# A change to a kernel

A Trainium2 kernel in raw Bass. Each change is traced through the code before it is run; then its result is given, and at the end why.

## The inputs

From the reference program:

~~~python
D_MODEL = 1024
BATCH = 1
SEQ = 512
DEPTH = 1
HEAD_DIM = 64
ATTN_SCALE = HEAD_DIM ** -0.5
QBLK = 128
A_HEADS = 8
A_LATENT = 128
IDX_HEADS = 8
IDX_DIM = 64
IDX_SCALE = (IDX_HEADS * IDX_DIM) ** -0.5
TOPK_MAX = 256
B_HEADS = 4
C_GROUPS = ((128, 1), (512, 4), (2048, 16))
C_HEADS_PER_GROUP = 4
C_HEADS = C_HEADS_PER_GROUP * len(C_GROUPS)
N_BUCKETS = 32
MAX_DISTANCE = 2048
N_BIAS_HEADS = A_HEADS + B_HEADS + C_HEADS
D_FF = -(-8 * D_MODEL // (3 * 256)) * 256
N_BRANCH = 3
IN_SPLITS = (A_HEADS * HEAD_DIM, A_LATENT, IDX_HEADS * IDX_DIM, IDX_DIM, IDX_HEADS,
             B_HEADS * 2 * HEAD_DIM, B_HEADS * 2 * HEAD_DIM, B_HEADS * 2 * HEAD_DIM,
             C_HEADS * HEAD_DIM, C_HEADS * HEAD_DIM, C_HEADS * HEAD_DIM,
             D_MODEL, D_MODEL, D_MODEL)
IN_WIDTH = sum(IN_SPLITS)
EPS = 1e-6
kernel_name = 'hybrid_dsa_diff_dilated_gated_block'
_drawn_inputs = setup_inputs
def setup_inputs(seed: int = 0) -> dict:
    key = jax.random.key(seed)
    ks = jax.random.split(key, 24)
    f32 = jnp.float32
    nrm = lambda k, shape, s: jax.random.normal(k, shape, f32) * s
    gain = lambda k, shape: 1.0 + 0.02 * jax.random.normal(k, shape, f32)
    L, D = DEPTH, D_MODEL
    return {
        'x': nrm(ks[0], (BATCH, SEQ, D), 1.0),
        'c': nrm(ks[1], (BATCH, D), 1.0),
        'w_ada': nrm(ks[2], (L, D, 6 * D), D ** -0.5),
        'b_ada': nrm(ks[3], (L, 6 * D), 0.02),
        'g_norm1': gain(ks[4], (L, D)),
        'w_in': nrm(ks[5], (L, D, IN_WIDTH), D ** -0.5),
        'w_uk': nrm(ks[6], (L, A_HEADS, HEAD_DIM, A_LATENT), HEAD_DIM ** -0.5),
        'w_uv': nrm(ks[7], (L, A_HEADS, A_LATENT, HEAD_DIM), A_LATENT ** -0.5),
        'g_kv': gain(ks[8], (L, A_LATENT)),
        'lam_q1': nrm(ks[9], (L, HEAD_DIM), 0.1),
        'lam_k1': nrm(ks[10], (L, HEAD_DIM), 0.1),
        'lam_q2': nrm(ks[11], (L, HEAD_DIM), 0.1),
        'lam_k2': nrm(ks[12], (L, HEAD_DIM), 0.1),
        'g_subln': gain(ks[13], (L, 2 * HEAD_DIM)),
        'w_branch_a': nrm(ks[14], (L, A_HEADS * HEAD_DIM, D), (A_HEADS * HEAD_DIM) ** -0.5),
        'w_branch_b': nrm(ks[15], (L, B_HEADS * 2 * HEAD_DIM, D), (B_HEADS * 2 * HEAD_DIM) ** -0.5),
        'w_branch_c': nrm(ks[16], (L, C_HEADS_PER_GROUP * HEAD_DIM, D), (C_HEADS_PER_GROUP * HEAD_DIM) ** -0.5),
        'w_out': nrm(ks[17], (L, D, D), D ** -0.5),
        'g_norm2': gain(ks[18], (L, D)),
        'w_gate_up': nrm(ks[19], (L, D, 2 * D_FF), D ** -0.5),
        'w_down': nrm(ks[20], (L, D_FF, D), D_FF ** -0.5),
        'rel_bias': nrm(ks[21], (N_BUCKETS, N_BIAS_HEADS), 0.5),
        'g_final': gain(ks[22], (D,)),
    }
def setup_inputs(seed=0):
    import zlib
    import numpy as np
    out = dict(_drawn_inputs(seed))
    spreads = {}
    factors = {'g_norm1': 4.097,
     'g_kv': 8.0,
     'lam_q1': 22.987,
     'lam_k1': 34.566,
     'lam_k2': 40.128,
     'g_subln': 28.778,
     'g_norm2': 4.641,
     'g_final': 8.138,
     'lam_q2': 8.0}
    for name, (base, spread) in spreads.items():
        noise = np.random.default_rng([zlib.crc32(name.encode()), seed]).standard_normal(out[name].shape)
        drawn = base * np.exp(spread * noise) if base else spread * noise
        out[name] = __import__('jax').numpy.asarray(drawn.astype(out[name].dtype))
    for name, factor in factors.items():
        out[name] = (out[name] * factor).astype(out[name].dtype)
    return out
~~~

## The kernel

This version passes the check below. Parts that the changes do not touch are left out, as marked.

~~~python
from contextlib import ExitStack
import concourse.bass as bass
from concourse import mybir
F32 = mybir.dt.float32
F32R = mybir.dt.float32r
ALU = mybir.AluOpType
ACT = mybir.ActivationFunctionType
P = 128
D = 1024
S = 512
KT = D // P
NBLK = S // P
DH = 64
A_H, B_H, C_H = 8, 4, 4
DFF = 2816
FT = DFF // P
CW = 256
TOPK = 128
EPS = 1e-6
ATTN_SCALE = DH ** -0.5
IDX_SCALE = (8 * 64) ** -0.5
LAM_INIT = 0.8 - 0.6
BIG = 1e30
UNSEEN = -3.0e38
TAKEN = -3.4e38
COL_AQ, COL_AKV, COL_IQ, COL_IKW = 0, 512, 640, 1152
COL_BQ, COL_BK, COL_BV = 1224, 1736, 2248
COL_CQ, COL_CK, COL_CV = 2760, 3528, 4296
COL_Z = 5064
W_AB, W_C0, W_C1 = 640, 384, 256
FL_AB = 0
FL_C0 = FL_AB + 12 * W_AB
FL_C1 = FL_C0 + 4 * W_C0
FL_C2 = FL_C1 + 4 * W_C1
FL_W = FL_C2 + 4 * W_C1
ROW_AB, ROW_C0, ROW_C1, ROW_C2, ROW_W = 0, 640, 1024, 1280, 1536
CH_A, CH_CQK, CH_CV, CH_BQK, CH_BV, CH_Z, CH_OUT, CH_GU, CH_DN, CH_END = 0, 6, 12, 14, 18, 20, 40, 43, 65, 77
TL_A, TL_CQK, TL_CV, TL_ATT = 0, 14, 26, 30
MIX_C1, MIX_A, MIX_B, N_MIX = 16, 32, 64, 80
N_STEP = 88
FIRST_KTS = (range(0, 5), range(5, 8))
# ... lines 42 to 48 stand in the diff
        return v - 2 if v % 2 else v - 3
    return min(v - 2, N_MIX - 1)
def multiplied_upto(v):
    if v < MIX_B:
        return v - 4 if v % 2 else v - 3
    return min(v - 3, N_MIX - 1)
def steps_begun_at(v):
    if v < MIX_B:
        return () if v % 2 else (v, v + 1)
    return (v,) if v < N_MIX else ()
def transposes_at(v):
    return range(max(transposed_upto(v - 1) + 1, 0), transposed_upto(v) + 1)
def products_at(v):
# ... lines 62 to 67 stand in the diff
    return v // 4 if v < MIX_A else v % 4
def width_of(v):
    if v < MIX_C1:
        return P if v < 4 else 2 * P
    if v < MIX_A:
        return 2 * P
    return P * (v % 4 + 1)
def index_steps(t):
    return range(4 * (t - 7), 4 * (t - 7) + 4) if t < 10 else range(12 + 3 * (t - 10), 15 + 3 * (t - 10))
def qlat_at(v):
    return {30: (0,), 34: (1,), 37: (2, 3), 45: (4, 5), 53: (6, 7)}.get(v, ())
def uv_after(p):
    return {37: 0, 41: 1, 45: 2, 50: 3, 54: 4, 58: 5, 62: 6, 64: 7}.get(p)
def ob_at(v):
    return (v - 73) // 4 if 73 <= v <= 85 and (v - 73) % 4 == 0 else None
def dense_at(v):
    if v < MIX_B + 2 and v % 2:
        return None
    if v < MIX_A:
        return ("bqk", v // 4), range(2 * (v % 4), 2 * (v % 4) + 4)
    n, part = divmod(v - MIX_A - 2, 4)
    if 0 <= n < 8:
        return ("bv", n), range(2 * part, 2 * part + 4)
    for n, v0 in enumerate(Z_STEPS):
        if v0 <= v < v0 + 3:
            return ("z", n), (range(0, 3), range(3, 6), range(6, 8))[v - v0]
    return None
def dense_ending_at(v):
    d = dense_at(v)
    return d[0] if d is not None and KT - 1 in d[1] else None
def chunk_starting_at(v):
# ... lines 99 to 105 stand in the diff
    for v in range(N_STEP):
        if len(qlat_at(v)) == 1:
            names.append(("qlat", qlat_at(v)[0]))
        if dense_at(v) is not None and 0 in dense_at(v)[1]:
            names.append(dense_at(v)[0])
        for p in products_at(v):
            if uv_after(p) is not None:
                names.append(("uv", uv_after(p)))
        if len(qlat_at(v)) == 2:
            names += [("qlat", h) for h in qlat_at(v)]
        if v in OC_STEPS:
            names.append(("oc", OC_STEPS.index(v)))
        if ob_at(v) is not None:
            names.append(("ob", ob_at(v)))
    return {n: TL_ATT + t for t, n in enumerate(names)}
ATT_TILE = attention_tiles()
TL_Z = TL_ATT + len(ATT_TILE)
TL_OUT = TL_Z + 42
def tile_z(g):
    return TL_Z + 6 + 12 * (g - 1) if g else TL_Z
def chunk_z(g):
    return CH_Z + 5 * g
TL_GU = TL_OUT
HW = D // 2
QW = HW // 2
DN_KTS = ((0, 4), (4, 8), (8, 12), (12, 16), (16, 20), (20, 22), (20, 22), (0, 4), (4, 8), (8, 12), (12, 16), (16, 20))
assert TL_Z % 2 == 0
def use(n, i=0, per=0):
    assert per % 2 == 0
    return n % 2, n // 2 + (per // 2) * i
def hybrid_block(nc, a, out):
    ctx = ExitStack()
    def place(name, at_kb, shape, dt=F32):
        return nc.alloc_sbuf_tensor_at(name, shape, dt, offset=16512 + int(at_kb * 1024))
    def sem(name):
        return ctx.enter_context(nc.semaphore(name))
    with ctx:
        h_hi = place("h_hi", 0, [P, KT, S], F32R)
        h_lo = place("h_lo", 16, [P, KT, S], F32R)
        w_raw = [place(f"w_raw{s}", 32 + 8 * s, [P, KT, CW]) for s in range(2)]
        w_hi = [place(f"w_hi{s}", 48 + 8 * s, [P, KT, CW], F32R) for s in range(2)]
        w_lo = [place(f"w_lo{s}", 64 + 8 * s, [P, KT, CW], F32R) for s in range(2)]
        ident = place("ident", 80, [P, P])
        ones = place("ones", 80.5, [P, P])
        gkv = place("gkv", 81, [P, P])
        cst = place("cst", 81.5, [P, 768])
        R = 84.5
        x_nat = place("x_nat", R + 33, [P, NBLK, D])
        junk = [place(f"junk{b}", R + 49 + 4 * b, [P, D]) for b in range(2)]
        prow = place("prow", R + 57, [P, P])
# ... lines 156 to 158 left out
        lamv = place("lamv", R + 71.5, [P, 4, DH])
        lamj = place("lamj", R + 73, [P, 2, DH])
# ... lines 161 to 178 left out
        bqk = place("bqk", R + 69, [P, 8, S])
# ... lines 180 to 200 left out
        w_uv = place("w_uv_sb", R + 121.25, [P, A_H, DH])
# ... lines 202 to 256 left out
        s_ps = [bank("s_ps0"), bank("s_ps1")]
# ... lines 258 to 260 left out
        query_ps = [tile_ps[0], tile_ps[1], s_ps[0], s_ps[1]]
# ... lines 262 to 264 left out
        first_ps = [t_ps[0], t_ps[1], s_ps[0], s_ps[1]]
# ... lines 266 to 339 left out
        tab_in = [sem("tab_in0"), sem("tab_in1")]
        scores_made = sem("scores_made")
# ... lines 342 to 397 left out
        def out_bank(b, half_):
            return [[s_ps[0], s_ps[1], o_ps[0], o_ps[1]], [t_ps[1], tile_ps[0], tile_ps[1], s_ps[0]]][half_][b]
        def xt_bank(kt):
            return [s_ps[0], s_ps[1], t_ps[0], t_ps[1]][kt % 4]
        def product_bank(t):
            n = t - TL_Z
            return {0: s_ps[0], 1: s_ps[1], 4: t_ps[0], 5: t_ps[1]}.get(n, tile_ps[t % 2])
# ... lines 405 to 407 left out
        def nl_of(k):
            if k < MIX_B:
                return nl[k % NL_RING], (k - NL_RING if k >= NL_RING else None)
            j = k - MIX_B
# ... lines 412 to 414 left out
            return b, (MIX_B - 7 + j if j < 7 else mix_of(k - NLB_RING))
        def table_of(v):
# ... lines 417 to 419 left out
            if v < MIX_A:
# ... lines 421 to 423 left out
        def cols(c0, n):
            return w_in[:, c0:c0 + n].rearrange("(k p) n -> p k n", p=P)
        @block.sync
        def _(sp):
            n_loaded = [0, 0]
            def load(n, parts):
# ... lines 430 to 432 left out
                for kt, c0, src in parts:
                    sp.dma_start(w_raw[s][:, 0:kt, c0:c0 + src.shape[2]], src).then_inc(w_loaded[s], 16)
# ... lines 435 to 454 left out
            with sp.Fori(0, 3) as i:
                for j, c0 in enumerate((COL_CQ, COL_CK)):
                    s, k = use(CH_CQK + j, i, 2)
                    sp.wait_ge(w_split[s], k)
                    sp.dma_start(w_raw[s][:], w_in[:, bass.ds(c0 + i * CW, CW)].rearrange("(k p) n -> p k n", p=P)) \
# ... lines 460 to 475 left out
            with sp.Fori(0, 2) as i:
                for j, c0 in enumerate((COL_BQ, COL_BK)):
                    s, k = use(CH_BQK + j, i, 2)
                    sp.wait_ge(w_split[s], k)
                    sp.dma_start(w_raw[s][:], w_in[:, bass.ds(c0 + i * CW, CW)].rearrange("(k p) n -> p k n", p=P)) \
# ... lines 481 to 484 left out
            for n in range(A_H + B_H):
                if n < 2:
                    sp.wait_ge(shifted, MIX_C1)
                elif n - 2 < A_H:
                    sp.wait_ge(shifted, MIX_A + 4 * (n - 1))
                else:
                    sp.wait_ge(shifted, MIX_B + 8 * (n - 1 - A_H))
# ... lines 492 to 572 left out
        def _(pool):
# ... lines 574 to 599 left out
            for j, n in enumerate(("lam_q1", "lam_k1", "lam_q2", "lam_k2")):
                pool.dma_start(lamv[:, j, :], a[n].to_broadcast([P, DH])).then_inc(small_in, 16)
            pool.dma_start(gkv[:], a["g_kv"].to_broadcast([P, P])).then_inc(small_in, 16)
            pool.wait_ge(brow_out, 3)
            for r0, n, c0, w, f0 in ((0, 12, ROW_AB, W_AB, FL_AB), (12, 4, ROW_C0, W_C0, FL_C0),
                                     (16, 4, ROW_C1, W_C1, FL_C1), (20, 4, ROW_C2, W_C1, FL_C2)):
                pool.dma_start(row_dram[0, f0:f0 + n * w].rearrange("(n w) -> n w", w=w), brow[r0:r0 + n, c0:c0 + w]) \
# ... lines 607 to 613 left out
            def mask_table(v):
                h, i = divmod(v - MIX_A, 4)
# ... lines 616 to 621 left out
                pool.wait_ge(shifted, max(v - 1, MIX_A))
                pool.tensor_tensor(tm[v % 2][:, 0:w], table_of(v), score[:, off:off + w], ALU.add) \
                    .then_inc(masked, 1)
            for v in range(MIX_A - 1, MIX_B + 16 + 1):
                if MIX_A <= v + 1 < MIX_B:
                    mask_table(v + 1)
                if MIX_A <= v - 1 < MIX_B:
                    pool.wait_ge(recip_made, v - MIX_A)
                    b = nl_of(v - 1)[0][:, 0:width_of(v - 1)]
                    pool.tensor_scalar(b, b, recip[:, v - 1:v], 1.0, ALU.mult, ALU.mult).then_inc(normed, 1)
                if MIX_B <= v - 1 < N_MIX:
                    k = subs_of(v - 1)[1]
                    pool.wait_ge(recip_made, v - MIX_A)
# ... lines 635 to 671 left out
        def _(pe):
# ... lines 673 to 676 left out
            def tile_start(t, i=0, per=0):
# ... lines 678 to 680 left out
                elif t >= 2:
# ... lines 682 to 713 left out
            pe.transpose(s_ps[0][:, 0:81], prow[0:81, :], ident[0:81, 0:81]).then_inc(pe0, 1)
            pe.wait_ge(oh_in, 32)
            for j in range(3):
                pe.matmul([t_ps[0], t_ps[1], s_ps[1]][j][0:24, :], relb[:, :], onehot[:, j * S:(j + 1) * S],
# ... lines 718 to 818 left out
            def index_scores(n):
# ... lines 820 to 822 left out
                ps = [s_ps[0], s_ps[1], t_ps[0], t_ps[1]][n % 4]
                pe.matmul(ps[:, 0:P * (i + 1)], iq_split[:, h, i * P:(i + 1) * P],
                          ik_hi[:, 0:P * (i + 1)], start=True, stop=False)
                pe.matmul(ps[:, 0:P * (i + 1)], iq_split[:, h, i * P:(i + 1) * P],
# ... lines 827 to 830 left out
            for r in range(NBLK):
                mm = pe.transpose(o_ps[0][:, 8 * r:8 * r + 8], iw_T[64:72, r * P:(r + 1) * P], ident[64:72, 64:72])
            mm.then_inc(akv_t, 1)
            wait_tile_out(pe, 4)
            for r in range(NBLK):
                mm = pe.transpose(o_ps[1][:, r * P:(r + 1) * P], akv_T[:, r * P:(r + 1) * P], ident[:])
            mm.then_inc(akv_t, 1)
            for t in (7, 8, 9):
                if t == 8:
                    s = chunk_ready(4)
                for q, n in enumerate(index_steps(t)):
                    project(s, t, h_hi, h_lo, straight[2 * q:2 * q + 2], t % 2 * P, first=q == 0, last=q == 3)
                    index_scores(n)
            s = chunk_ready(5)
            for r in range(NBLK):
                b = tile_start(10 + r)
                for q, n in enumerate(index_steps(10 + r)):
                    for kt in (range(0, 3), range(3, 6), range(6, 8))[q]:
                        hh, hl = h_hi[:, kt, r * P:(r + 1) * P], h_lo[:, kt, r * P:(r + 1) * P]
                        pe.matmul(tile_ps[b][:, 0:CW], hh, w_hi[s][:, kt, :], start=kt == 0, stop=False)
                        pe.matmul(tile_ps[b][:, 0:CW], hh, w_lo[s][:, kt, :], start=False, stop=False)
                        mm = pe.matmul(tile_ps[b][:, 0:CW], hl, w_hi[s][:, kt, :], start=False, stop=kt == KT - 1)
                    if q == 2:
                        mm.then_inc(tile_made[b], 1)
                    index_scores(n)
            pe.wait_ge(kv_norm, 1)
            for r in range(NBLK):
                mm = pe.transpose(o_ps[1][:, r * P:(r + 1) * P], kv_nat[:, r, :], ident[:])
            mm.then_inc(kvt_made, 1)
            with pe.Fori(0, 3) as i:
                for j in range(2):
                    project_two(CH_CQK + j, TL_CQK + 2 * j, i, 2, 4)
            def turn_values(m):
                wait_tile_out(pe, TL_CV + m)
                if m >= 2:
                    pe.wait_ge(cv_copied, m - 1)
                for r in range(NBLK):
                    mm = pe.transpose(t_ps[m % 2][:, r * P:(r + 1) * P], pt[m % 2][:, r * P:(r + 1) * P], ident[:])
                mm.then_inc(cv_turned, 1)
            s = chunk_ready(12)
            for m in range(2):
                project(s, TL_CV + m, h_hi, h_lo, straight, m * P)
            s = chunk_ready(13)
            project(s, TL_CV + 2, h_hi, h_lo, straight, 0)
            turn_values(0)
            turn_values(1)
            project(s, TL_CV + 3, h_hi, h_lo, straight, P)
            turn_values(2)
            def near(t, h):
                return cqk[DH * (h % 2):DH * (h % 2) + DH, t + h // 2, :]
# ... lines 881 to 887 stand in the diff
                    h = v % 4
                    mm = pe.matmul(ps[:, 0:w], near(0, h)[:, i * P:(i + 1) * P],
                                   near(6, h)[:, (i + 1) * P - w:(i + 1) * P], start=True, stop=True)
                elif v < MIX_A:
                    h, r = v % 4, (v - MIX_C1) // 4
                    for g in range(2):
                        mm = pe.matmul(ps[:, g * P:(g + 1) * P], near(2 + 2 * g, h)[:, r * P:(r + 1) * P],
                                       near(8 + 2 * g, h)[:, r * P:(r + 1) * P], start=True, stop=True)
                elif v < MIX_B:
                    h = (v - MIX_A) // 4
                    if i == 0:
                        wait_tile_out(pe, ATT_TILE["qlat", h])
# ... lines 900 to 906 stand in the diff
                if v < MIX_A:
                    pe.wait_ge(exped, v + 1)
                elif v < MIX_B:
                    pe.wait_ge(normed, v - MIX_A + 1)
                else:
                    pe.wait_ge(mixed, v - MIX_B + 1)
                if v >= 2:
                    pe.wait_ge(pt_ready, v - 1)
                src = nl_of(subs_of(v)[0])[0]
                for j in range(width_of(v) // P):
                    mm = pe.transpose(t_ps[v % 2][:, j * P:(j + 1) * P], src[:, j * P:(j + 1) * P], ident[:])
                mm.then_inc(transposed, 1)
            def times_values(v):
                if v == MIX_B:
                    wait_tile_out(pe, ATT_TILE["bv", 6])
                    wait_tile_out(pe, ATT_TILE["bv", 7])
                pe.wait_ge(pt_ready, v + 1)
                g = v // 4
                if v % 4 == 0 and g >= 2:
                    if v < MIX_A + 8:
                        pe.wait_ge(o_read[g % 2], g // 2)
                    elif v < MIX_B + 8:
                        pe.wait_ge(olat_in, g - 2 - MIX_A // 4 + 1)
                    else:
                        pe.wait_ge(ob_scaled, g - 2 - MIX_B // 4 + 1)
                o, p_t, nj = o_ps[g % 2], pt[v % 2], width_of(v) // P
                for j in range(nj):
                    p_j, flags = p_t[:, j * P:(j + 1) * P], dict(start=j == 0, stop=j == nj - 1)
                    if v < MIX_C1:
                        h, i = v % 4, v // 4
                        mm = pe.matmul(o[:, h * DH:(h + 1) * DH], p_j, cv[:, i + 1 - nj + j, h * DH:(h + 1) * DH],
                                       **flags)
                    elif v < MIX_A:
                        h, r = v % 4, (v - MIX_C1) // 4
                        c0 = CW * (1 + j) + h * DH
                        mm = pe.matmul(o[:, h * DH:(h + 1) * DH], p_j, cv[:, r, c0:c0 + DH], **flags)
                    elif v < MIX_B:
                        i = v % 4
                        mm = pe.matmul(o[:, i * P:(i + 1) * P], kv_nat[:, j, :], p_j, **flags)
                    else:
                        h, i = (v - MIX_B) // 4, v % 4
                        mm = pe.matmul(o[:, i * P:(i + 1) * P], p_j, bv[:, j, h * P:(h + 1) * P], **flags)
                if v % 4 == 3:
                    mm.then_inc(o_made[g % 2], 1)
                else:
                    mm.then_inc(pt_used, 1)
            def latent_queries(h):
                b = tile_start(ATT_TILE["qlat", h])
                if h == 0:
                    pe.wait_ge(wu_in, 32)
                d0 = DH * (h % 2)
                pe.matmul(tile_ps[b][:], w_uk[d0:d0 + DH, h // 2, :], aq_T[d0:d0 + DH, h // 2, :],
                          start=True, stop=True).then_inc(tile_made[b], 1)
            def up_values(h):
                b = tile_start(ATT_TILE["uv", h])
                pe.wait_ge(olat_in, h + 1)
                pe.matmul(tile_ps[b][0:DH, :], w_uv[:, h, :], olat[:], start=True, stop=True) \
                    .then_inc(tile_made[b], 1)
            def transpose_c(t):
                b = tile_start(ATT_TILE["oc", t])
                pe.wait_ge(oc_mixed, NBLK)
                for r in range(NBLK):
                    mm = pe.transpose(tile_ps[b][:, r * P:(r + 1) * P], o_near[:, r, t * P:(t + 1) * P], ident[:])
                mm.then_inc(tile_made[b], 1)
            def transpose_b(h):
                b = tile_start(ATT_TILE["ob", h])
                pe.wait_ge(ob_scaled, h + 1)
                for r in range(NBLK):
                    mm = pe.transpose(tile_ps[b][:, r * P:(r + 1) * P], olat[:, r * P:(r + 1) * P], ident[:])
                mm.then_inc(tile_made[b], 1)
            def project_z(v):
                if chunk_starting_at(v) is not None:
                    chunk_ready(chunk_starting_at(v))
                (_, n), kts = dense_at(v)
                project((CH_Z + n // 2) % 2, ATT_TILE["z", n], h_hi, h_lo, [(k, k) for k in kts], n % 2 * P,
                        first=0 in kts, last=KT - 1 in kts)
            def project_b(v):
                if chunk_starting_at(v) is not None:
                    chunk_ready(chunk_starting_at(v))
                (kind, n), kts = dense_at(v)
                t = ATT_TILE[kind, n]
                if kind == "bqk":
                    project((CH_BQK + n // 2) % 2, t, h_hi, h_lo, [(k, k) for k in kts], n % 2 * P,
                            first=0 in kts, last=KT - 1 in kts)
                    return
                s, r = (CH_BV + n // 4) % 2, n % 4
                b = tile_start(t) if 0 in kts else t % 2
                for kt in kts:
                    hh, hl = h_hi[:, kt, r * P:(r + 1) * P], h_lo[:, kt, r * P:(r + 1) * P]
                    pe.matmul(tile_ps[b][:, 0:CW], hh, w_hi[s][:, kt, :], start=kt == 0, stop=False)
                    pe.matmul(tile_ps[b][:, 0:CW], hh, w_lo[s][:, kt, :], start=False, stop=False)
                    mm = pe.matmul(tile_ps[b][:, 0:CW], hl, w_hi[s][:, kt, :], start=False, stop=kt == KT - 1)
                if KT - 1 in kts:
                    mm.then_inc(tile_made[b], 1)
            pe.wait_ge(idx_relu, 24)
            pe.wait_ge(kv_ready, 1)
            for v in range(N_STEP):
                if len(qlat_at(v)) == 1:
                    latent_queries(qlat_at(v)[0])
# ... lines 1006 to 1014 stand in the diff
                    else:
                        project_b(v)
                if v == 0:
                    turn_values(3)
                for p in products_at(v):
                    if uv_after(p) is not None:
                        up_values(uv_after(p))
                for t in transposes_at(v):
                    if t < 2:
                        pe.wait_ge(cv_copied, 3 + t)
                    transpose_probs(t)
                for p in products_at(v):
                    times_values(p)
                if len(qlat_at(v)) == 2:
                    for h in qlat_at(v):
                        latent_queries(h)
                if v in OC_STEPS:
                    transpose_c(OC_STEPS.index(v))
                if ob_at(v) is not None:
                    transpose_b(ob_at(v))
            four, of_c = straight[0:4], [(4, 0), (5, 1)]
            s = chunk_ready(chunk_z(0) + 3)
            for m in (1, 0):
                project(s, TL_Z + m, oa_hi, oa_lo, four, m * P, bank=product_bank(TL_Z + m))
            wait_tile_out(pe, ATT_TILE["ob", 2])
            wait_tile_out(pe, ATT_TILE["ob", 3])
            s = chunk_ready(chunk_z(0) + 4)
            for m in (1, 0):
                project(s, TL_Z + 2 + m, ob_hi, ob_lo, four, m * P)
            for m in (1, 0):
                project(s, TL_Z + 4 + m, oc_hi, oc_lo, of_c, m * P, bank=product_bank(TL_Z + 4 + m))
            for g in range(1, 4):
                ch, tl = chunk_z(g), tile_z(g)
                project_two(ch + 0, tl + 0)
                project_two(ch + 1, tl + 2, x=(oa_hi, oa_lo), kts=four)
                project_two(ch + 2, tl + 4)
                project_two(ch + 3, tl + 6)
                project_two(ch + 4, tl + 8, x=(ob_hi, ob_lo), kts=four)
                pe.wait_ge(ada2_added, 8 * g)
                if g == 1:
                    gate_row(ada2_sum, s_ps)
                else:
                    mod_columns(ada2_sum, 8, 8 + 8 * g)
                project_two(ch + 4, tl + 10, x=(oc_hi, oc_lo), kts=of_c)
            def turned(kt, c0, n):
                return first_ps[kt // 2][:, kt % 2 * 2 * P + c0:kt % 2 * 2 * P + c0 + n]
            def turn_normed(b):
                if b == 0:
                    pe.wait_ge(out_read, NBLK)
                if b == 2:
# ... lines 1065 to 1175 left out
        def _(act):
            def make_hi(n, t_before, i=0, per=0, tper=0, used=None, kt=KT, wide=0, part=False, n_cols=CW):
# ... lines 1178 to 1181 left out
                elif t_before is not None:
# ... lines 1183 to 1189 left out
            def evacuate(t, dst, scale=1.0, i=0, per=0, width=S, parts=P):
                wait_tile_made(act, t, i, per)
                b = t % 2
                nc.scalar.activation(dst, tile_ps[b][0:parts, 0:width], ACT.Copy, scale=scale) \
                    .then_inc(tile_out[b], 1)
            act.wait_ge(cols_ready, 1)
            act.activation(c_exp, c_col, ACT.Exp, scale=-1.0).then_inc(c_exp_made, 1)
            for b in range(NBLK):
# ... lines 1198 to 1200 left out
                act.activation(junk[b % 2][:], x_nat[:, b, :], ACT.Square, scale=D ** -0.5,
                               accum_out=ms_x[:, b:b + 1]).then_inc(x_sq, 1)
            for j, ps in enumerate((t_ps[0], t_ps[1], s_ps[1])):
                act.wait_ge(pe0, j + 2)
                act.activation(brow[:, j * S:(j + 1) * S], ps[0:24, :], ACT.Copy).then_inc(brow_out, 1)
            act.wait_ge(pow_out, 1)
            for b in range(2):
                act.activation(x_nat[:, b, :], x_nat[:, b, :], ACT.Copy, scale=rs_x[:, b:b + 1]).then_inc(x_scaled, 1)
# ... lines 1209 to 1211 left out
            def hidden_hi(kt):
                act.activation(h_hi[:, kt, :], x_T[:, kt, :], ACT.Identity, bias=shift1[:, kt:kt + 1],
                               scale=amp1[:, kt:kt + 1]).then_inc(h_hi_made, 1)
# ... lines 1215 to 1233 left out
            def query_hi(t):
                wait_tile_made(act, t)
                act.activation(iq_split[0:DH, 2 * t, :], query_ps[t][0:DH, :], ACT.Copy)
                act.activation(iq_split[DH:P, 2 * t + 1, :], query_ps[t][DH:P, :], ACT.Copy).then_inc(iq_hi_made, 1)
# ... lines 1238 to 1244 left out
            act.activation(ik_hi[0:DH, :], key_ps[1][0:DH, :], ACT.Copy)
            act.activation(ik_hi[DH:P, :], key_ps[1][0:DH, :], ACT.Copy)
            act.activation(iw_T[64:72, :], key_ps[1][64:72, :], ACT.Copy, scale=IDX_SCALE).then_inc(ik_hi_made, 1)
            make_hi(4, 5)
            def index_relu(n):
# ... lines 1250 to 1253 left out
                act.activation(relu_t[n % 4][:, 0:w], [s_ps[0], s_ps[1], t_ps[0], t_ps[1]][n % 4][:, 0:w], ACT.Relu) \
# ... lines 1255 to 1264 left out
            for b in range(NBLK):
                blk = slice(b * P, (b + 1) * P)
                act.activation(junk[0][:, blk], o_ps[1][:, blk], ACT.Square, scale=P ** -0.5,
# ... lines 1268 to 1275 left out
            def evacuate_residues(t, dst, scale=1.0):
                wait_tile_made(act, t)
                nc.scalar.activation(dst.rearrange("p (r t) -> p r t", r=4),
                                     tile_ps[t % 2][:].rearrange("p (t r) -> p r t", r=4), ACT.Copy, scale=scale) \
                    .then_inc(tile_out[t % 2], 1)
            for i in range(3):
                for j, scale in enumerate((-ATTN_SCALE, 1.0)):
                    make_hi(CH_CQK + 2 * i + j + 1, TL_CQK + 4 * i + 2 * j - 1)
                    for m in range(2):
                        t, dst = TL_CQK + 4 * i + 2 * j + m, cqk[:, 2 * i + 6 * j + m, :]
                        if i == 0:
                            evacuate(t, dst, scale)
                        else:
                            evacuate_residues(t, dst, scale)
# ... lines 1290 to 1304 left out
            def exponentials(k):
                act.wait_ge(shifted, k + 1)
                b = nl_of(k)[0][:, 0:width_of(mix_of(k))]
                act.activation(b, b, ACT.Exp, bias=negmax[:, k:k + 1], scale=-1.0,
# ... lines 1309 to 1319 left out
            def split_hi(name, dst, parts=P, scale=1.0):
                t = ATT_TILE[name]
                wait_tile_made(act, t)
                act.activation(dst, tile_ps[t % 2][0:parts, :], ACT.Copy, scale=scale).then_inc(att_hi, 1)
            for v in range(N_STEP):
                if v and dense_ending_at(v - 1) is not None:
                    kind, n = dense_ending_at(v - 1)
                    if kind == "bqk":
                        evacuate(ATT_TILE["bqk", n], bqk[:, n // 2 // 2 * 2 + n // 2 % 2 * 4 + n % 2, :],
                                 1.0 if n // 2 % 2 else -ATTN_SCALE)
                    elif kind == "bv":
                        evacuate(ATT_TILE["bv", n], bv[:, n % 4, n // 4 * CW:(n // 4 + 1) * CW], width=CW)
                for u in steps_begun_at(v):
                    for k in subs_of(u):
# ... lines 1334 to 1336 left out
                if v and chunk_starting_at(v - 1) is not None:
                    n = chunk_starting_at(v - 1)
                    before = {14: TL_CV + 3, 18: ATT_TILE["bqk", 7], 19: ATT_TILE["bv", 3], 20: ATT_TILE["bv", 7],
# ... lines 1340 to 1353 left out
                for p in products_at(v):
                    if uv_after(p) is not None:
                        h = uv_after(p)
                        d0 = DH * (h % 2)
                        split_hi(("uv", h), oa_hi[d0:d0 + DH, h // 2, :], DH)
                if chunk_starting_at(v) in (18, 19):
                    n = chunk_starting_at(v) + 1
                    make_hi(n, ATT_TILE["bqk", 7] if n == 19 else ATT_TILE["bv", 3], kt=4, part=True)
# ... lines 1362 to 1365 left out
                for p in products_at(v):
                    if MIX_A <= p < MIX_B and p % 4 == 3:
                        g = p // 4
                        act.wait_ge(o_made[g % 2], g // 2 + 1)
                        if p > MIX_A + 3:
                            wait_tile_made(act, ATT_TILE["uv", (p - MIX_A) // 4 - 1])
                        act.activation(olat[:], o_ps[g % 2][:], ACT.Copy).then_inc(olat_in, 1)
                    if MIX_B <= p and p % 4 == 3:
                        g, h = p // 4, (p - MIX_B) // 4
# ... lines 1375 to 1377 left out
                        for i in range(NBLK):
                            act.activation(junk_b[:, i * P:(i + 1) * P], o_ps[g % 2][:, i * P:(i + 1) * P], ACT.Square,
                                           scale=P ** -0.5, accum_out=ms_b[:, 4 * h + i:4 * h + i + 1]) \
# ... lines 1381 to 1387 left out
                if ob_at(v) is not None:
                    split_hi(("ob", ob_at(v)), ob_hi[:, ob_at(v), :], scale=g_sub_s)
# ... lines 1390 to 1419 left out
            def square_half(b, h, made, first, done, junk_of):
# ... lines 1421 to 1423 left out
                elif h:
                    act.wait_ge(first, b + 3)
                act.activation(junk_of[b % 2][:], x1[:, b, h * HW:(h + 1) * HW], ACT.Square, scale=D ** -0.5,
# ... lines 1427 to 1435 left out
            def scale_first(b):
# ... lines 1437 to 1439 left out
                act.activation(xn[b % 2][:, 0:HW], x1[:, b, 0:HW], ACT.Copy, scale=rs_n[:, b:b + 1])                     .then_inc(xn_made[0], 1)
            def normed_hi(p, kts):
                act.wait_ge(xn_turned, 2 * p + 2)
                for kt in kts:
                    act.activation(h_hi[:, kt, 2 * P * p:2 * P * (p + 1)],
                                   first_ps[kt // 2][:, kt % 2 * 2 * P:(kt % 2 + 1) * 2 * P], ACT.Identity,
                                   bias=shift2[:, kt:kt + 1], scale=amp2[:, kt:kt + 1]).then_inc(h2_hi_made, 1)
# ... lines 1447 to 1481 left out
            for c in range(1, 12):
                if c == 1:
                    used = None
                elif c == 7:
# ... lines 1486 to 1492 left out
            for b in range(NBLK):
                if b < NBLK - 1:
                    square_half(b, 1, x2_made, half2_sq, x2_sq, sq2_junk)
                else:
                    for q in range(2):
                        act.wait_ge(x2_made, NBLK + q)
                        act.wait_ge(x2_sq, NBLK - 2 + q)
                        act.activation(sq2_junk[1 - q][:, 0:QW], x1[:, b, HW + q * QW:HW + (q + 1) * QW], ACT.Square,
                                       scale=D ** -0.5, accum_out=ms_q if q else ms_n[:, b:b + 1]).then_inc(x2_sq, 1)
                act.wait_ge(rstd2, b + 1)
                act.wait_ge(x2_scaled, b + 1)
                act.activation(o_nat[:, b, 0:HW], x1[:, b, 0:HW], ACT.Copy, scale=rs_n[:, b:b + 1]) \
# ... lines 1505 to 1508 left out
        def _(dve):
# ... lines 1510 to 1526 left out
            dve.tensor_copy(pcol, s_ps[0][:, 0:81]).then_inc(cols_ready, 1)
# ... lines 1528 to 1550 left out
            def amplitude(q):
                dve.wait_ge(mod1_made, q + 1)
                k0, n = FIRST_KTS[q][0], len(FIRST_KTS[q])
                for g in range(2):
                    c0 = 8 * g + k0
                    ins = dve.tensor_tensor(mod[:, c0:c0 + n], [sum_ps, last_ps][q][g][:, 0:n, 0], b_ada[:, c0:c0 + n], ALU.add)
# ... lines 1557 to 1591 left out
            for j in range(2):
                ins = dve.tensor_tensor_reduce(out=lamj[:, j, :], in0=lamv[:, 2 * j, :], in1=lamv[:, 2 * j + 1, :],
                                               scale=1.0, scalar=0.0, op0=ALU.mult, op1=ALU.add,
# ... lines 1595 to 1600 left out
            def query_lo(t):
                dve.wait_ge(iq_hi_made, t + 1)
                for h, (d0, d1) in ((2 * t, (0, DH)), (2 * t + 1, (DH, 0))):
                    ins = dve.tensor_tensor(iq_split[d1:d1 + DH, h, :], query_ps[t][d0:d0 + DH, :],
                                            iq_split[d0:d0 + DH, h, :].bitcast(F32), ALU.subtract)
# ... lines 1606 to 1611 left out
            for d1 in (0, DH):
                ins = dve.tensor_tensor(ik_lo[d1:d1 + DH, :], key_ps[1][0:DH, :], ik_hi[0:DH, :].bitcast(F32),
# ... lines 1614 to 1620 left out
            def index_add(n):
                h, i = n // 3, n % 3 + 1
                c0, w = blocks[i]
                acc = score[:, c0:c0 + w]
# ... lines 1625 to 1634 left out
                if n == 12:
                    dve.wait_ge(kv_sq, NBLK)
                    dve.tensor_scalar(ms_kv, ms_kv, EPS, None, ALU.add).then_inc(pow_in, 1)
                if n == 13:
                    make_lo(6)
                if n == 17:
                    dve.wait_ge(pow_out, 2)
                    for b in range(NBLK):
                        ins = dve.scalar_tensor_tensor(out=kv_nat[:, b, :], in0=o_ps[1][:, b * P:(b + 1) * P],
                                                       scalar=rs_kv[:, b:b + 1], in1=gkv[:], op0=ALU.mult,
                                                       op1=ALU.mult)
                    ins.then_inc(kv_norm, 1)
            dve.wait_ge(idx_added, 24)
            def select_keys(group, done, n_ops, i=0, per=0):
                n = done
                before = {}
                for _ in range(4):
                    for blk in group:
                        c0, w = blocks[blk]
                        if blk in before:
                            dve.wait_ge(topk_seq, before[blk] + per * i)
                            if per:
                                dve.sem_inc(topk_step, 1)
                        dve.max(top8[:, 8 * blk - 8:8 * blk], score[:, c0:c0 + w]).then_inc(topk_seq, 1)
                        n += 1
                        before[blk] = n
                    for blk in group:
                        c0, w = blocks[blk]
                        dve.wait_ge(topk_seq, before[blk] + per * i)
                        if per:
                            dve.sem_inc(topk_step, 1)
                        dve.match_replace(out=score[:, c0:c0 + w], in_to_replace=top8[:, 8 * blk - 8:8 * blk],
                                          in_values=score[:, c0:c0 + w], imm_value=TAKEN).then_inc(topk_seq, 1)
                        n += 1
                        before[blk] = n
                assert n == done + n_ops
                dve.wait_ge(topk_seq, n + per * i)
            dve.wait_ge(kvt_made, 1)
            dve.tensor_copy(kv_T[:], o_ps[1][:]).then_inc(kv_ready, 1)
            assert TOPK == 8 * 4 * (3 + 1)
            with dve.Fori(0, 3) as i:
                make_lo(CH_CQK + 1, i, 2)
                select_keys((1, 2), 0, 16, i, 24)
                make_lo(CH_CQK + 2, i, 2)
                select_keys((3,), 16, 8, i, 24)
            make_lo(13)
            select_keys((1, 2), 72, 16)
            make_lo(14)
            select_keys((3,), 88, 8)
            dve.tensor_scalar(score[:], score[:], (TAKEN + UNSEEN) / 2, BIG, ALU.is_gt, ALU.mult) \
                .then_inc(mask_ready, 1)
            def shift(k):
                v = mix_of(k)
                w = width_of(v)
                dve.wait_ge(scores_made, k + 1)
                if k == 0:
                    dve.wait_ge(tab_near_in, 16)
                if k == MIX_C1:
                    dve.wait_ge(tab_far_in, 32)
                table = table_of(v)
                if MIX_A <= v < MIX_B:
                    h, i = divmod(v - MIX_A, 4)
                    if i:
                        dve.wait_ge(masked, 3 * h + i)
                        table = tm[v % 2][:, 0:w]
                    else:
                        dve.wait_ge(tab_in[h % 2], 16 * (h // 2 + 1))
                elif v >= MIX_B and v % 4 == 0:
                    h = (v - MIX_B) // 4 + A_H
                    dve.wait_ge(tab_in[h % 2], 16 * (h // 2 + 1))
# ... lines 1705 to 1711 stand in the diff
                t = ATT_TILE[name]
                dve.wait_ge(att_hi, n + 1)
                src = tile_ps[t % 2][0:parts, :]
                if scale is None:
                    dve.tensor_tensor(dst, src, hi.bitcast(F32), ALU.subtract).then_inc(tile_out[t % 2], 1)
                else:
                    dve.scalar_tensor_tensor(out=dst, in0=src, scalar=scale, in1=hi.bitcast(F32), op0=ALU.mult,
                                             op1=ALU.subtract).then_inc(tile_out[t % 2], 1)
            def reciprocal(u):
                if MIX_A <= u < MIX_B:
                    dve.wait_ge(exped, u + 1)
                    dve.reciprocal(recip[:, u:u + 1], expsum[:, u:u + 1]).then_inc(recip_made, 1)
            n_split = 0
            for v in range(N_STEP):
                for u in steps_begun_at(v):
                    shift(subs_of(u)[0])
                if v % 2:
                    for u in (v - 1, v):
                        reciprocal(u)
                if v < MIX_B and lo_at(v) is not None:
                    make_lo(lo_at(v))
                if MIX_B <= v - 1 < N_MIX:
                    k0, k1 = subs_of(v - 1)
                    dve.wait_ge(exped, k1 + 1)
                    dve.reciprocal(recip[:, k0:k1 + 1], expsum[:, k0:k1 + 1]).then_inc(recip_made, 1)
                if MIX_B <= v < N_MIX:
                    shift(subs_of(v)[1])
                if MIX_B <= v - 1 < N_MIX:
                    k0, k1 = subs_of(v - 1)
                    w = width_of(v - 1)
                    dve.wait_ge(normed, v - MIX_A)
                    b0, b1 = nl_of(k0)[0][:, 0:w], nl_of(k1)[0][:, 0:w]
                    dve.scalar_tensor_tensor(out=b0, in0=b0, scalar=recip[:, k0:k0 + 1], in1=b1, op0=ALU.mult,
                                             op1=ALU.add).then_inc(mixed, 1)
                if v >= MIX_B and lo_at(v) is not None:
                    make_lo(lo_at(v), kt=4 if lo_at(v) == chunk_z(0) + 3 else KT)
                for p in products_at(v):
                    if uv_after(p) is not None:
                        h = uv_after(p)
                        d0 = DH * (h % 2)
                        split_lo(n_split, ("uv", h), oa_lo[d0:d0 + DH, h // 2, :], oa_hi[d0:d0 + DH, h // 2, :], DH)
                        n_split += 1
                for p in products_at(v):
                    if p < MIX_A and p % 4 == 3:
                        g = p // 4
                        dve.wait_ge(o_made[g % 2], g // 2 + 1)
                        dst = o_near[:, g, :] if g < 4 else o_far[:, g - 4, 0:CW]
                        dve.tensor_copy(dst, o_ps[g % 2][:, 0:CW]).then_inc(o_read[g % 2], 1)
                        if g == 7:
                            dve.wait_ge(exped, MIX_A)
# ... lines 1762 to 1786 left out
                if 45 <= v < 45 + NBLK:
                    b = v - 45
                    for g, o in enumerate((o_near[:, b, :], o_far[:, b, 0:CW])):
                        o_h = o.rearrange("p (h e) -> p h e", e=DH)
                        w_h = c_wgt[:, 16 * g + 4 * b:16 * g + 4 * b + 4].unsqueeze(2).to_broadcast([P, 4, DH])
# ... lines 1792 to 1801 left out
                if v >= 72 and (v - 72) % 4 == 0 and h < B_H:
                    g = MIX_B // 4 + h
# ... lines 1804 to 1816 left out
                if ob_at(v) is not None:
                    h = ob_at(v)
                    split_lo(n_split, ("ob", h), ob_lo[:, h, :], ob_hi[:, h, :], scale=g_sub_s)
# ... lines 1820 to 1866 left out
            for g in range(1, 4):
                ch, tl = chunk_z(g), tile_z(g)
                make_lo(ch + 1, kt=4)
                if g == 2:
                    dve.wait_ge(gate1_in, 16)
                    dve.wait_ge(mod_made, 1)
                    for j in range(2):
                        ins = dve.tensor_tensor(gate1_row[:, j * HW:(j + 1) * HW], s_ps[j][:],
# ... lines 1875 to 2009 left out
def bias_onehot():
# ... lines 2011 to 2018 left out
    def fill(c0, dist, seen, step=1):
        for j, (d, ok) in enumerate(zip(dist, seen)):
            hot[bucket(d * step) if ok else 32, c0 + j] = -1.0 if ok else BIG
# ... lines 2022 to 2044 left out
~~~

## The check

Each version is built for the chip and then run in the instruction-level simulator with its race detector on. The run must end, and the outputs must be finite and agree with the reference within bounds. A version can fail by a data race, a semaphore race, a deadlock, NaN or inf, wrong values, a read of memory that it has not written, or a refusal by the build. The simulator fills memory that was never written with NaN and refuses most reads of bytes that still belong to an earlier tile.

## Change 1, to the kernel above

~~~diff
--- before.py
+++ after.py
@@ -42,7 +42,7 @@
 SUM_W = 100
 N_DIRECT = (2, 1)
 OC_STEPS = (51, 57)
-Z_STEPS = (66, 69, 72, 76, 80, 84)
+Z_STEPS = (66, 70, 74, 78, 81, 84)
 NL_RING, NLB_RING = 4, 7
 def transposed_upto(v):
     if v < MIX_B:
@@ -62,6 +62,8 @@
     return range(max(multiplied_upto(v - 1) + 1, 0), multiplied_upto(v) + 1)
 def subs_of(v):
     return [v] if v < MIX_B else [MIX_B + 2 * (v - MIX_B), MIX_B + 2 * (v - MIX_B) + 1]
+def shares_bank(v):
+    return v >= MIX_B and v % 4 == 1
 def mix_of(k):
     return k if k < MIX_B else MIX_B + (k - MIX_B) // 2
 def blk_of(v):
@@ -99,7 +101,7 @@
     return {0: 14, 8: 15, 16: 16, 24: 17, MIX_A + 2: 18, MIX_A + 18: 19, Z_STEPS[0]: 20, Z_STEPS[2]: 21,
             Z_STEPS[4]: 22}.get(v)
 def lo_at(v):
-    return {2: 15, 10: 16, 18: 17, 26: 18, MIX_A + 5: 19, MIX_A + 21: 20, Z_STEPS[0] + 2: 21, Z_STEPS[2] + 4: 22,
+    return {2: 15, 10: 16, 18: 17, 26: 18, MIX_A + 5: 19, MIX_A + 21: 20, Z_STEPS[0] + 2: 21, Z_STEPS[2] + 2: 22,
             Z_STEPS[4] + 2: 23}.get(v)
 def attention_tiles():
     names = []
@@ -881,7 +883,7 @@
             def scores(k):
                 v = mix_of(k)
                 w, i = width_of(v), blk_of(v)
-                if k >= 2:
+                if k >= 2 and not shares_bank(v):
                     pe.wait_ge(shifted, k - 1)
                 ps = s_ps[k % 2]
                 if v < MIX_C1:
@@ -900,7 +902,8 @@
                     mm = pe.matmul(ps[:, 0:w], qlat[h % 3][:, i * P:(i + 1) * P], kv_T[:, 0:w], start=True, stop=True)
                 else:
                     h, m = (v - MIX_B) // 4, k % 2
-                    mm = pe.matmul(ps[:, 0:w], bqk[DH * m:DH * m + DH, h, i * P:(i + 1) * P],
+                    c0 = P if shares_bank(v) else 0
+                    mm = pe.matmul(ps[:, c0:c0 + w], bqk[DH * m:DH * m + DH, h, i * P:(i + 1) * P],
                                    bqk[DH * m:DH * m + DH, 4 + h, 0:w], start=True, stop=True)
                 mm.then_inc(scores_made, 1)
             def transpose_probs(v):
@@ -1006,9 +1009,13 @@
                 if v == MIX_B:
                     wait_tile_out(pe, ATT_TILE["bqk", 6])
                     wait_tile_out(pe, ATT_TILE["bqk", 7])
-                for u in steps_begun_at(v):
-                    for k in subs_of(u):
+                if v >= MIX_B and v % 4 == 0 and v < N_MIX:
+                    for k in (*subs_of(v), *subs_of(v + 1)):
                         scores(k)
+                elif v < MIX_B or v % 4 > 1:
+                    for u in steps_begun_at(v):
+                        for k in subs_of(u):
+                            scores(k)
                 if dense_at(v) is not None:
                     if dense_at(v)[0][0] == "z":
                         project_z(v)
@@ -1705,7 +1712,8 @@
                 b, before = nl_of(k)
                 if before is not None:
                     dve.wait_ge(transposed, before + 1)
-                dve.tensor_tensor_reduce(out=b[:, 0:w], in0=s_ps[k % 2][:, 0:w], in1=table, scale=1.0, scalar=3e38,
+                c0 = P if shares_bank(v) else 0
+                dve.tensor_tensor_reduce(out=b[:, 0:w], in0=s_ps[k % 2][:, c0:c0 + w], in1=table, scale=1.0, scalar=3e38,
                                          op0=ALU.add, op1=ALU.min, accum_out=negmax[:, k:k + 1]) \
                     .then_inc(shifted, 1)
             def split_lo(n, name, dst, hi, parts=P, scale=None):
~~~

### Trace

1. Hunks in order.
   - `Z_STEPS` becomes (66, 70, 74, 78, 81, 84). It moves the z projections, their tile numbers and the chunk 21 and 22 starts.
   - `shares_bank(v)` is new and true for v = 65, 69, 73, 77 (and beyond).
   - `lo_at`: the chunk 22 key becomes `Z_STEPS[2] + 2`.
   - `scores(k)`: the `shifted` wait is dropped where `shares_bank(v)` holds.
   - The B-branch matmul writes `s_ps[k % 2]` from column c0 = 128 for those steps.
   - The PE main loop issues the scores of v and v + 1 together at v % 4 == 0 and none at v % 4 == 1.
   - DVE `shift` reads from the same c0.

2. z schedule. Each z tile takes three steps: 66-68, 70-72, 74-76, 78-80, 81-83, 84-86. None overlap and 86 < N_STEP = 88. `dense_at` tests `v0 <= v < v0 + 3`, so each step has one match. The bv range ends at (65 - 34)//4 = 7, so 66 is free. All k-tiles 0..7 are covered in three parts. Closed.

3. Tile banks under the new order. Does an open z group share a bank with a tile that starts inside it? From `attention_tiles`, a dense start is named before the products and before ob of the same step. The order is z0 (66), uv7 (p = 64 is multiplied at v = 67), z1 (70), ob0 (73), z2 (74), ob1 (77), z3 (78), z4 (81), ob2 (81), z5 (84), ob3 (85). With z0 on parity a, the parities are a, a+1, a, a+1, a, a+1, a, a+1, a, a+1, a. ob2 (a) runs inside z4 (a+1), and ob3 (a) inside z5 (a+1). z3, on ob2's bank, ended at 80. PE issues in the same order as the names, so the counters per bank stay monotone. The number of names is unchanged, so `TL_Z % 2 == 0` and `product_bank` are unaffected. The ACT code that evacuates z tiles is partly left out, so its order beside ob cannot be checked.

4. Chunks. `chunk_starting_at` gives 66:20, 74:21, 81:22. z(n) uses chunk 20 + n//2, so z2 at 74 starts chunk 21 and z4 at 81 starts chunk 22. `lo_at` gives 68:21, 76:22, 83:23. Chunk 21's low part at 68 precedes its use at 74. Chunk 22's at 76 precedes 81, and it overwrites slot 0, last used by z1 ending at 72. Chunk 23's at 83 overwrites slot 1, last used by z3 ending at 80. The keys collide with no others (37, 53). The ACT `before` map is partly left out. Nothing printed closes a cycle.

5. Which scores are issued? At v = 64: `subs_of(64)` = 64, 65 and `subs_of(65)` = 66, 67. At v = 65 the elif fails (65 % 4 = 1), so nothing. At 66: 68, 69. At 67: 70, 71. At 68: 72, 73, 74, 75. At the last group, 76: 88..91; at 78: 92, 93; at 79: 94, 95. At 80, v < N_MIX fails, the elif is entered only for v % 4 > 1, and `steps_begun_at` is empty from 80 on. Every k once, in order, so `scores_made` reaches k + 1 at score k. DVE's wait on it keeps its meaning.

6. Are the operands ready early? k = 66 reads head 0 of `bqk`, rows of blocks 0 and 1. Head (65 - 64)//4 = 0 is the same head as step 64. The waits for bqk tiles 6 and 7 stand before the scores at v = 64. Pulling a step forward never crosses a head. Closed.

7. Columns and data. For v = 65, w = 128 * 2 = 256 and c0 = 128, so columns 128:384 are written, inside 512 fp32. Step 64 has w = 128, columns 0:128. The bytes are disjoint. `start=True` on the later matmul clears written-bits of the bank, not data, as the Trainium skill's PSUM page states. Each score is a single start/stop matmul, so no partial sum is lost. DVE reads `c0:c0 + w` with the same rule, giving 256 columns against the table's 256. Values agree.

8. Older readers of columns 128:384. k = 74 writes bank `s_ps[0]`. Before it PE executed k = 72, whose wait is `shifted >= 71`, so shift(70), the previous reader of that bank, is finished. For k = 75, k = 73 waited for 72. Then k = 76 waits for 75, so shift(74) is done. Shifts run in order, so shift(72) is done too. Byte overlap is excluded.

9. Deadlock? Removing a wait adds no cycle. k = 68 at v = 66 waits for `shifted >= 67`, supplied by shift(66) at DVE step 65. That shift needs `scores_made >= 67`, already issued at PE step 64. No cycle is seen in the printed lines.

10. Same bank, two engines. Question: what orders the matmul of k = 66 with shift(64)? PE runs k = 64 into `s_ps[0][:, 0:128]` and increments `scores_made` to 65. DVE, waiting at `scores_made, 65`, may then read `s_ps[0][:, 0:128]` in the reduce. PE goes on to k = 65 in `s_ps[1]`, then k = 66 in `s_ps[0][:, 128:384]`. Its only guard would have been `pe.wait_ge(shifted, 65)`, and `if k >= 2 and not shares_bank(v)` skips it. The only wait between, that of k = 65 for `shifted >= 64`, covers shift(63) and not shift(64), and nothing in the B branch waits.

11. So the TensorE write of bank `s_ps[0]` and the VectorE read of the same bank, on all four quadrants, are unordered. k = 67 against shift(65) in `s_ps[1]` is the same. It repeats at 68, 72 and 76. The PSUM page of the Trainium skill says the collision is by bank and quadrant, disjoint columns included, and that the hardware does not arbitrate. Disjoint columns in step 7 therefore do not close this. Could timing separate them? shift(64) starts once k = 64 completes, and k = 66 starts after just one 128-column matmul. Overlap is likely, and no semaphore forbids it.

12. Does the printed code elsewhere lean on sharing a bank across engines? `query_lo` waits for `iq_hi_made`, `split_lo` waits for `att_hi`, the key split follows `ik_hi_made`, and the `FIRST_KTS` halves sit in separate `sum_ps` and `last_ps`. Readers of one bank are kept apart in these places, so no counterexample is visible.

13. Weighing. The z reschedule, chunk timing, columns and values hold on the printed lines. The fault met first is at step 64: the write of k = 66 into `s_ps[0]` beside DVE's read of k = 64 in the same bank, with the wait removed and none replacing it. The forecast is a PSUM bank conflict reported as a race. The doubt left is whether the detector judges by bank or by byte.

Verdict before the run: it fails with a data race (chance of passing: 14 in 100).

### Result

The version failed with a data race.

~~~text
PsumBankConflict: PSUM bank conflict (core 0): DVE READ(s_ps0) and the earlier PE WRITE(s_ps0) both use PSUM bank 2, partitions 0-31, and nothing orders them: the earlier instruction is PE instruction #1623 and engine DVE is only synchronized with PE instructions through #1621.
Prior Instruction I-2696 :  PE Matmult out=[dt.float32@s_ps0_set+128:[[512, 128], [1, 256]]] in=[dt.float32@bqk_109_set+2048:[[4096, 64], [1, 256]], dt.float32@bqk_109_set+128:[[4096, 64], [1, 128]]] start_tensor_calc=True stop_tensor_calc=True tile_size=(64, 128) tile_position=(0, 0)  update:S[scores_made]++1
Current Instruction I-7092 : DVE TENSOR_TENSOR_REDUCE_ADD_MIN wait:S[tab_in0]>=80 out=[dt.float32@nlb0_136_set:[[512, 128], [1, 128]], dt.float32@cst_60_set+358:[[768, 128], [1, 1]]] in=[dt.float32@s_ps0_set:[[512, 128], [1, 128]], dt.float32@tab0_128_set+384:[[512, 128], [1, 128]], 300000000000000000000000000000000000000, 1] isa_opcode=174 verify=True op_name=TENSOR_TENSOR_REDUCE_ADD_MIN rd1_en=True subdim=0 shape=CustomDveShape.TTSS imm2=0.0 row=2 perf_max=0 stateful=False 
~~~

## Trying a fix

Steps 10 and 11 found it: PE #1623 is k = 66, writing `s_ps0_set+128`, against `shift(64)`, I-7092; DVE is synchronized only through PE #1621. The repair must finish both writes to a shared bank before DVE's first read, keeping the grouped scores free of the removed wait.

~~~diff
--- before.py
+++ after.py
@@ -1694,5 +1694,5 @@
                 v = mix_of(k)
                 w = width_of(v)
-                dve.wait_ge(scores_made, k + 1)
+                dve.wait_ge(scores_made, k + 3 if v >= MIX_B and v % 4 == 0 else k + 1)
                 if k == 0:
                     dve.wait_ge(tab_near_in, 16)
~~~

At step 64 the counts become 67 and 68, so k = 66 and k = 67 are complete before the reads of k = 64 and k = 65. All four matmuls need only shifts before the group, so no cycle appears; the last group reaches 92 of 96. Step 66 still waits for shift(66). Both column ranges keep their data. The main risk is the z schedule in the left-out ACT and DVE lines, which the first fault may have hidden. Chance of passing: 80 in 100.

The patched version passed the check.

The run confirms that the raised counts order both writes to each shared bank before its first read, and that the z schedule passes beside them; the patched version was not run on a chip. The patch cures the fault and keeps the four grouped scores without the removed wait. It gives up the overlap of shift(64) with scores 65 and 66, and of shift(65) with 66 and 67, at each group. No other printed place needs mending.

## Why change 1 failed

The deciding rule, in the message and in the Trainium skill's PSUM page, is that engines collide by bank and quadrant, disjoint columns included. Before the change, `pe.wait_ge(shifted, k - 1)` for every k >= 2 kept each score behind the last read of its bank. By that page a chip can be harmed too: where the write and the read overlap in time, the run ends with error 1004 and the reader mostly gets wrong data (not run).

The trace in hindsight. The forecast was right, by the right cause. Step 10 decided it, with the skipped wait for 65, and step 11 applied the bank rule to disjoint columns. The result settles the doubt of step 13: for accesses of two engines to PSUM the checker judges by bank and quadrant, not by byte. Steps 3 and 4 rested partly on left-out ACT lines, as they say; the patched version passed with that z schedule in place. Step 12 leaned on the unprinted wait for `ik_hi_made` and the unprinted definitions of `sum_ps` and `last_ps` without saying so, though the verdict did not depend on it. The trace named no second fault, and the run of the patched version showed none.

To carry over. When a change packs a second matmul output into other columns of a PSUM bank and drops the wait between them, check that every access to that bank by another engine in the same quadrants is ordered against each of the two writes. The read may wait for both writes, or the second write may wait for the read; disjoint columns do not order or separate the engines.
